# A change to a kernel

A Trainium2 kernel in raw Bass. Each change is traced through the code before it is run; then its result is given, and at the end why.

## The inputs

From the reference program:

~~~python
D_MODEL = 1024
BATCH = 1
SEQ = 256
DEPTH = 2
D_MIX = D_MODEL
HG_HEADS = 4
HG_DK = 128
HG_DV = 128
HG_W = HG_HEADS * HG_DV
HG_CHUNK = 64
NSA_HEADS = 8
NSA_KV_HEADS = 2
NSA_DH = 64
NSA_G = NSA_HEADS // NSA_KV_HEADS
NSA_W = NSA_HEADS * NSA_DH
KV_W = NSA_KV_HEADS * NSA_DH
CMP_BLOCK = 32
CMP_STRIDE = 16
CMP_HIDDEN = 128
SLC_BLOCK = 64
SLC_TOPK = 16
SLC_Q_BLOCK = 64
WINDOW = 512
Q_BLOCK = 128
FORCE_SCORE = 1e4
ROPE_THETA = 500000.0
ROPE_DIM = NSA_DH // 4
PLE_DIM = 256
RMS_EPS = 1e-6
IN_SPLITS = (HG_W,) * 5 + (NSA_W,) + (KV_W,) * 6 + (3 * NSA_HEADS, NSA_W)
IN_COLS = 5 * HG_W + NSA_W + 6 * KV_W + 3 * NSA_HEADS + NSA_W
N_EVEN = (DEPTH + 1) // 2
N_ODD = DEPTH // 2
LRU_WIDTH = D_MODEL // 2
LRU_HEADS = 8
LRU_HEAD_DIM = LRU_WIDTH // LRU_HEADS
LRU_CONV = 4
LRU_C = 8.0
LRU_MIN_RAD = 0.9
LRU_MAX_RAD = 0.999
SC_WIDTH = D_MODEL // 2
SC_CONV = 3
EVEN_IN = 2 * LRU_WIDTH + 3 * SC_WIDTH
SGU_WIDTH = D_MODEL // 2
SGU_HEADS = 8
CHUNK = 128
FOX_HEADS = 8
def setup_inputs(seed=0):
    out = dict(first_inputs(seed))
    for name, value in second_inputs(seed + 1).items():
        if name != "x":
            out[name + "_2"] = value
    return out
def setup_inputs(seed=0):
    import zlib
    import numpy as np
    out = dict(_drawn_inputs(seed))
    spreads = {}
    factors = {'hgrn_onorm_g': 4.602,
     'nsa_qnorm_g': 8.0,
     'nsa_knorm_g': 8.0,
     'cmp_pe': 4.902,
     'ple_norm_g': 5.378,
     'lru_ba_2': 8.0,
     'lru_bx_2': 5.257,
     'sgu_norm_2': 5.59,
     'fox_bf_2': 4.945,
     'sgu_b_2': 2.892}
    for name, (base, spread) in spreads.items():
        noise = np.random.default_rng([zlib.crc32(name.encode()), seed]).standard_normal(out[name].shape)
        drawn = base * np.exp(spread * noise) if base else spread * noise
        out[name] = __import__('jax').numpy.asarray(drawn.astype(out[name].dtype))
    for name, factor in factors.items():
        out[name] = (out[name] * factor).astype(out[name].dtype)
    return out
~~~

## The kernel

This version passes the check below. Parts that the changes do not touch are left out, as marked.

~~~python
from contextlib import ExitStack
import numpy as np
import concourse.bass as bass
from concourse import mybir
P = 128
T = 256
NT = T // P
D = 1024
ND = D // P
DEPTH = 2
HALF = 512
NH4 = HALF // P
# ... lines 13 to 21 left out
SLOTS = 3
# ... lines 23 to 29 left out
F32 = mybir.dt.float32
# ... lines 31 to 34 left out
LOG_EXP = "natural_log_exp_and_others"
EXP_TANH = "exp_and_others"
CONST_COLS = {}
def const_table():
# ... lines 39 to 56 stand in the diff
    parts += [("cmp_neg", ((1 - seen) * NEG).reshape(P, NT * 16)), ("cmp_seen", seen.reshape(P, NT * 16))]
    parts.append(("head16", (p[:, None] // 16 == np.arange(8)[None, :]).astype(float)))
    parts.append(("sum_of_four", (p[:, None] % 32 == np.arange(32)[None, :]).astype(float)))
    parts.append(("upper", (p[:, None] <= p[None, :]).astype(float)))
    parts.append(("causal_neg", np.where(p[None, :] > p[:, None], NEG, 0.0)))
    at = 0
    for name, a in parts:
        CONST_COLS[name] = (at, a.shape[1])
        at += a.shape[1]
    s, t = p[:, None] % BLK, np.arange(BLK)[None, :]
    levels = [s == t]
    for n in range(1, NBLK_LVL):
        h = 1 << (n - 1)
        levels.append((s // (2 * h) == t // (2 * h)) & (s % (2 * h) < h) & (t % (2 * h) >= h))
    masks = np.stack(levels, axis=1).astype(np.int32).reshape(P, NBLK_LVL * BLK)
    return np.concatenate([a for _, a in parts], axis=1).astype(np.float32), masks
const_table()
NCONST = max(a + n for a, n in CONST_COLS.values())
VEC_ROWS = [("norm_g", 16), ("ple_norm_g", 16), ("hgrn_lb", 8), ("hgrn_onorm_g", 2), ("nsa_qnorm_g", 2),
            ("nsa_knorm_g", 6), ("cmp_pe", 64), ("mix0_norm_2", 8), ("lru_conv_w_2", 16), ("lru_conv_b_2", 4),
# ... lines 77 to 117 left out
    def put(key, src, c0, n, split=True):
# ... lines 119 to 134 left out
LOADS, LOAD_NO, SPLIT_NO = panel_plan()
# ... lines 136 to 140 left out
def build(nc, a, out):
    fills = {}
    bank_fills = [0] * 8
    with ExitStack() as ctx:
# ... lines 145 to 147 left out
        def sem(name):
            if name not in sems:
                sems[name] = ctx.enter_context(nc.semaphore(name))
            return sems[name]
        PS = ctx.enter_context(nc.psum_tensor("ps", [P, 4096], F32))
        ps = [PS[:, 512 * b:512 * (b + 1)] for b in range(8)]
# ... lines 154 to 161 left out
        def v3(t, n, off=0):
            w = t.shape[1] - off
            return t[:, off:off + w].rearrange("p (n w) -> p n w", n=n)
# ... lines 165 to 180 left out
        GQ = sb("q_gain_scaled", 2)
# ... lines 182 to 189 left out
        SG = FLV = sb("gate_o", 1024)
        unscaled_at = nc.sbuf_base
        HZ = sb("gate_z", 1024)
        NZ = sb("nsa_z", 1024)
        QN = sb("q_nope", 1024)
# ... lines 195 to 197 left out
        QR = sb("q_rope", 1024)
# ... lines 199 to 201 left out
        KN = sb("k_normed", 512)
        UK = sb("k_rope_terms", 1024)
        KZ = sb("k_padded", 2048)
        first_low_at = nc.sbuf_base
        PB = sb("probs", 2 * 768)
# ... lines 207 to 210 left out
        PCT = sb("cmp_probs_t", 256)
# ... lines 212 to 224 left out
        ZR = sb("zeros", P)
        NT16 = sb("head_stats", 16)
        raw, high_slots, low_slots = ([t[:, s * PANEL:(s + 1) * PANEL] for s in range(SLOTS)] for t in (RAW, HI, LO))
        def const(name):
            at, n = CONST_COLS[name]
            return CN[:, at:at + n]
        def vec(name, n=0, m=1):
            at = VEC_AT[name] + n
            return VC[:, at:at + m]
        h3, xf3, sq3, xh3, xl3 = (v3(t, ND) for t in (H, XF, SQ, XH, XL))
        x_parts = XP[:, :].rearrange("p (s c t) -> p s c t", s=2, c=ND)
        ident = const("ident")
# ... lines 237 to 263 left out
        def full(eng, name):
            b, k = fills[name]
            eng.wait_ge(psum_full[b], k + 1)
        def free(name):
            return psum_free[fills[name][0]]
        def drained(eng, name):
            b, k = fills[name]
            eng.wait_ge(psum_free[b], k + 1)
        def bank(name):
            return ps[fills[name][0]]
# ... lines 274 to 276 left out
        for name, rows in VEC_ROWS:
# ... lines 278 to 282 left out
            while done_rows < rows:
                at = VEC_AT[name] + done_rows
                n = min(rows - done_rows, P - at % P)
                for c0 in ((0, 64) if wide64 else (0,)):
                    vec_dmas.append((at // P, at % P, n, c0, c0 + (64 if wide64 else P),
# ... lines 288 to 292 left out
        ident_landed, const_landed, masks_landed = sem("ident_landed"), sem("const_landed"), sem("level_masks_landed")
# ... lines 294 to 308 left out
        hg_ready = sem("hg_keys_ready")
        level_ready = sem("hg_level_ready")
        spread_ready = sem("decay_blocks_spread")
        qsq_ready, ksq_ready = sem("q_squares_ready"), sem("k_squares_ready")
# ... lines 313 to 319 stand in the diff
        kc_ready = sem("cmp_k_ready")
        cmp_shift_ready, cmp_exp_ready, cp_ready = (sem("cmp_shifted_ready"), sem("cmp_exp_ready"),
                                                    sem("cmp_probs_ready"))
# ... lines 323 to 340 left out
        glu = [v3(t, 4) for t in (SG, HZ)]
        ones, head_ones = const("ones"), const("head_ones")
# ... lines 343 to 364 left out
        def _(pe):
            last_done = [None]
            def begin(name, b):
                k = bank_fills[b]
                bank_fills[b] += 1
                fills[name] = (b, k)
                if k > 0:
                    pe.wait_ge(psum_free[b], k)
                return ps[b]
            def done(name, ins):
                order_of[name] = len(order_of)
                ins.then_inc(psum_full[fills[name][0]], 1)
                last_done[0] = name
# ... lines 378 to 400 left out
            def parts(key, nk=ND, n=256):
# ... lines 402 to 625 left out
            for l in range(DEPTH):
# ... lines 627 to 635 left out
                if l == 0:
                    pe.wait_ge(const_landed, 16)
# ... lines 638 to 699 left out
                product(f"kss_{l}", 4, 512, head_ones, UK[:, 0:512])
# ... lines 701 to 703 left out
                begin(f"hid4_{l}", 3)
# ... lines 705 to 711 left out
                done(f"hid4_{l}", ins)
                release(("cmp0", l))
                release(("cmp1", l))
                todo(("hidden_parts",))
                gate_chunk()
                drained(pe, f"hid4_{l}")
                begin(f"hid_{l}", 3)
                for kv in range(2):
                    ins = pe.matmul(ps[3][:, kv * 32:(kv + 1) * 32], HP[:, kv * P:(kv + 1) * P],
# ... lines 721 to 741 stand in the diff
                product(f"vc_{l}", 3, 64, HIDV[:, :], W2[:, P:P + 64])
                todo(("cmp_kv",))
                gate_chunk()
# ... lines 745 to 748 left out
                begin(f"cross_{l}", 7)
# ... lines 750 to 752 left out
                done(f"cross_{l}", ins)
# ... lines 754 to 761 left out
                for g in range(2):
                    begin(f"o{g}_{l}", 5 + g)
                    for j in range(2):
                        hd = 2 * g + j
                        v = [vh[:, n, hd * P:(hd + 1) * P] for n in range(NT)]
                        pe.matmul(ps[5 + g][:, j * T:j * T + P], v[0], ad[:, hd, 0, :], start=True, stop=True)
                        pe.matmul(ps[5 + g][:, j * T + P:(j + 1) * T], v[0], ac[:, hd, :], start=True, stop=False)
                        ins = pe.matmul(ps[5 + g][:, j * T + P:(j + 1) * T], v[1], ad[:, hd, 1, :],
# ... lines 770 to 775 stand in the diff
                for n in range(NT):
                    for j in range(4):
                        s = n * P + j * 32
                        ins = pe.matmul(ps[3][:, s:s + 32].rearrange("p (r c) -> p r c", r=2),
                                        QN[:, j * T + n * P:j * T + (n + 1) * P],
                                        v3(KCZ, 2)[:, :, (j // 2) * 16:(j // 2) * 16 + 16], start=True, stop=True)
                done(f"cs_{l}", ins)
                todo(("cmp_softmax",))
                pe.wait_ge(osq_ready, l + 1)
                for g in range(2):
# ... lines 786 to 793 stand in the diff
                def pair_scores(j):
                    scores_of_kinds(f"n{l}", j, QR[:, j * T:(j + 1) * T], kz[:, :, :, j // 2, :])
                    todo(("scores", j))
                masks(f"n{l}", 0)
# ... lines 798 to 801 left out
                begin(f"ct_{l}", 7)
                for n in range(NT):
                    ins = pe.transpose(ps[7][:, n * P:(n + 1) * P], SC[:, n * P:(n + 1) * P], ident)
                done(f"ct_{l}", ins)
                todo(("copy", "ct"))
                def weigh(u):
# ... lines 808 to 811 left out
                    if u % 4 == 0:
                        begin(f"on{u // 4}_{l}", 1)
                        for i in range(2):
                            pe.matmul(ps[1][:, i * T:(i + 1) * T], VCB[:, (j + i) * P:(j + i + 1) * P], PCT[:, :],
# ... lines 816 to 834 left out
                def turned(u):
                    turn(f"n{l}", u, pidx + u)
                    todo(("turned", u))
# ... lines 838 to 913 left out
            for l in range(DEPTH):
# ... lines 915 to 936 left out
                else:
# ... lines 938 to 1029 left out
                    def turned(u):
                        turn("f", u, pidx + u)
                        todo(("turned", u))
# ... lines 1033 to 1171 left out
        def _(act):
            steps = [0]
            def link(ins):
                steps[0] += 1
                ins.then_inc(act_step, 1)
                act.wait_ge(act_step, steps[0])
            def f(dst, src, func, **kw):
                return nc.scalar.activation(dst, src, func, **kw)
            def copy_out(name, dst, src):
                full(act, name)
                nc.scalar.copy(dst, src).then_inc(free(name), 1)
            def high_part(n, slot, size=PANEL, when=None, landed=None):
# ... lines 1184 to 1188 left out
                nc.scalar.copy(high_slots[slot][:, 0:size], raw[n % SLOTS][:, 0:size]).then_inc(high_ready, 1)
# ... lines 1190 to 1203 left out
            def input_high(nidx, chunks=range(ND)):
                for c in chunks:
                    act.wait_ge(xf_ready, 8 * nidx + c + 1)
                    nc.scalar.copy(xh3[:, c, :], xf3[:, c, :]).then_inc(xh_ready, 1)
            def mixed_high(m, names, quarters=range(4)):
                for g in quarters:
# ... lines 1210 to 1214 left out
                    nc.scalar.copy(high[:, g * 512:(g + 1) * 512], Y[:, g * 512:(g + 1) * 512]).then_inc(yh_ready, 1)
            def log_exp():
                nc.scalar.preload_act_table_set(LOG_EXP)
            def unscaled_high(nidx, g):
                for c in (2 * g, 2 * g + 1):
                    f(uh[c], h3[:, c, :], ACT.Identity, scale=vec(gains[nidx][0], gains[nidx][1] + c)).then_inc(uh_ready, 1)
# ... lines 1221 to 1234 left out
            def norm(nidx):
                full(act, f"ms{nidx}")
                f(RINV[:, :], bank(f"ms{nidx}")[:, 0:T], ACT.Ln, bias=EPSC[:, 0:1],
                  scale=1.0 / D).then_inc(free(f"ms{nidx}"), 1)
# ... lines 1239 to 1242 left out
            def head_rinv(names, dst, width, n):
                for j, name in enumerate(names):
                    full(act, name)
                    w = n // len(names)
                    f(dst[:, j * w:(j + 1) * w], bank(name)[:, 0:w], ACT.Ln, bias=EPSC[:, 0:1],
                      scale=1.0 / width).then_inc(free(name), 1)
                drained(act, names[-1])
                return f(dst, dst, ACT.Exp, scale=-0.5)
            def exps(tag, u, pidx):
                bb = pidx % 2
                act.wait_ge(nmax_ready, 4 * DEPTH + u + 1)
                act.wait_ge(*turned[pidx - 2])
                for r in range(2):
# ... lines 1256 to 1260 left out
                    ins.then_inc(free(name), 1)
            def exps_of_kind(tag, j, k, pair):
# ... lines 1263 to 1265 left out
                for n, name in ((1, "W"), (0, "D")):
                    for r in range(2):
# ... lines 1268 to 1270 left out
                        if k == 1:
                            ins.then_inc(free(f"{tag}{name}{r}_{j}"), 1)
# ... lines 1273 to 1283 left out
            turned = {}
# ... lines 1285 to 1287 left out
            for g in range(4):
                full(act, f"x{g}")
                for c in (2 * g, 2 * g + 1):
                    f(first_uh[c], bank(f"x{g}")[:, (c % 2) * T:(c % 2 + 1) * T], ACT.Identity,
                      scale=vec("norm_g", c)).then_inc(uh_ready, 1)
                if g == 0:
                    act.wait_ge(half_landed, 16)
                    nc.scalar.copy(high_slots[0][:, 0:PANEL // 2], raw[0][:, 0:PANEL // 2]).then_inc(half_high, 1)
                if g == 2:
                    act.wait_ge(panel_landed[0], 16)
                    nc.scalar.copy(high_slots[0][:, PANEL // 2:], raw[0][:, PANEL // 2:]).then_inc(high_ready, 1)
# ... lines 1299 to 1315 left out
            f(RINV[:, :], bank("ms0")[:, 0:T], ACT.Ln, bias=EPSC[:, 0:1], scale=1.0 / D).then_inc(free("ms0"), 1)
# ... lines 1317 to 1323 left out
            for l in range(DEPTH):
# ... lines 1325 to 1341 left out
                    copy_out(f"hi{n}_{l}", vh[:, n, :], bank(f"hi{n}_{l}")[:, :])
                    split_after(f"hi{n}_{l}")
                if l == 0:
# ... lines 1345 to 1352 stand in the diff
                for place, step, *arg in agenda[l]:
                    if step == "copy" and arg[0] in tanh_dest:
                        name = f"{arg[0]}_{l}"
                        copy_out(name, dest[arg[0]], bank(name)[:, :])
                        if arg[0] == "hz0":
# ... lines 1358 to 1360 left out
                        f(tanh_dest[arg[0]], dest[arg[0]], ACT.Tanh, scale=0.5).then_inc(gate_tanh_ready, 1)
                    elif step == "copy":
                        name, dst = f"{arg[0]}_{l}", dest[arg[0]]
                        copy_out(name, dst, bank(name)[:, 0:dst.shape[1]])
                        if arg[0] == "nq1":
                            drained(act, name)
                            f(SQ[:, 0:1024], QN[:, :], ACT.Square).then_inc(qsq_ready, 1)
                    elif step == "blocks":
                        name = f"kcvc_{l}"
                        full(act, name)
                        src = v3(bank(name), 2)
                        for g in range(2):
                            s = src[64 * g:64 * g + 64]
                            nc.scalar.copy(K2[0:64, :, g, :], s)
                            ins = nc.scalar.copy(K2[64:128, :, g, 0:T - 1], s[:, :, 1:T])
                        ins.then_inc(free(name), 1)
                    elif step == "k_square":
                        name = f"ks_{l}"
                        copy_out(name, KN[:, :], bank(name)[:, :])
                        drained(act, name)
                        f(UK[:, 0:512], KN[:, :], ACT.Square).then_inc(ksq_ready, 1)
                    elif step == "gates":
                        for n in range(NT):
                            name = f"vv{n}_{l}"
                            full(act, name)
                            nc.scalar.copy(vt[:, :, n, :], bank(name)[:, 0:2 * P].rearrange("p (k d) -> p k d", k=2))
                            f(gates[:, n, :], bank(name)[:, 2 * P:VV], ACT.Exp, scale=-1.0).then_inc(free(name), 1)
                    elif step == "q_norm":
                        head_rinv([f"qss{j}_{l}" for j in range(2)], HZ[:, :], 64, 1024).then_inc(q_rinv_ready, 1)
                    elif step == "k_norm":
                        head_rinv([f"kss_{l}"], UK[:, 512:1024], 64, 512).then_inc(k_rinv_ready, 1)
                    elif step == "hidden_parts":
                        copy_out(f"hid4_{l}", HP, bank(f"hid4_{l}")[:, 0:256])
                    elif step == "hidden":
# ... lines 1395 to 1408 stand in the diff
                            r = slice(BLK * c, BLK * (c + 1))
                            ins = nc.scalar.copy(v3(AD, 8)[r, :, r], v3(AB, 8)[r])
                        ins.then_inc(spread_ready, 1)
                    elif step == "cross":
                        copy_out(f"cross_{l}", AC[:, :], bank(f"cross_{l}")[:, :])
                    elif step == "cmp_kv":
# ... lines 1415 to 1420 left out
                            copy_out(f"o{g}_{l}", QP[:, g * 512:(g + 1) * 512], bank(f"o{g}_{l}")[:, :])
                        drained(act, f"o1_{l}")
                        f(SQ[:, 0:1024], QP[:, :], ACT.Square).then_inc(osq_ready, 1)
                    elif step == "kc_norm":
                        head_rinv([f"kcss_{l}"], SS[:, 64:96], 64, 32).then_inc(kc_rinv_ready, 1)
                    elif step == "o_norm":
                        act.wait_ge(rope_ready, l + 1)
                        head_rinv([f"oss{g}_{l}" for g in range(2)], UK[:, :], P, 1024).then_inc(o_rinv_ready, 1)
                    elif step == "cmp_softmax":
                        act.wait_ge(cmp_shift_ready, l + 1)
                        f(SC[:, :], SC[:, :], ACT.Exp).then_inc(cmp_exp_ready, 1)
                    elif step == "scores":
                        if arg[0] == 0:
                            for k in range(2):
                                exps_of_kind(f"n{l}", 0, k, 4 * l)
                    elif step == "turned":
                        u = arg[0]
# ... lines 1438 to 1440 left out
                    elif step == "gate_tanh":
                        drained(act, f"hgo0_{l}")
                        drained(act, f"hgo1_{l}")
                        f(SG[:, :], SG[:, :], ACT.Tanh, scale=0.5).then_inc(sig_ready, 1)
                    elif step == "mixed_high":
                        mixed_high(l, [f"on0_{l}"], (arg[0],))
# ... lines 1447 to 1453 stand in the diff
                split_after(f"wo_{l}_0")
                squares(nidx, lambda g: drained(act, f"wo_{l}_{g}"), lambda g: split_after(f"wo_{l}_{max(2 * g, 1)}") if g < 2 else None)
                def pp_out(g):
# ... lines 1457 to 1464 left out
                for g in range(4):
                    name = f"pg{g}_{l}"
                    s = slice(g * 512, (g + 1) * 512)
                    full(act, name)
                    f(Y[:, s], bank(name)[:, :], ACT.Sigmoid).then_inc(free(name), 1)
# ... lines 1470 to 1474 left out
            for l in range(DEPTH):
                if l == 0:
# ... lines 1477 to 1491 left out
                    for g in range(2):
                        full(act, f"ga{g}")
                        f(SG[:, g * 512:(g + 1) * 512], bank(f"ga{g}")[:, :],
                          ACT.Gelu_apprx_tanh).then_inc(free(f"ga{g}"), 1)
                        split_after(f"ga{g}")
                    for name, dst, bias in (("lr", HZ, "lru_ba_2"), ("li", NZ, "lru_bx_2")):
                        for g in range(2):
# ... lines 1499 to 1503 left out
                            ins.then_inc(free(f"{name}{g}"), 1)
# ... lines 1505 to 1514 left out
                    f(QR[:, :], QR[:, :], ACT.Sqrt).then_inc(act_part, 1)
# ... lines 1516 to 1533 left out
                else:
# ... lines 1535 to 1546 left out
                    for g in range(2):
# ... lines 1548 to 1550 left out
                        nc.scalar.copy(kz[64:128, g, 1, :, :], src[64:128]).then_inc(free(f"fk{g}"), 1)
# ... lines 1552 to 1556 left out
                    for place, step, *arg in agenda[DEPTH + l]:
# ... lines 1558 to 1567 left out
                        elif step == "zg":
                            for n in range(NT):
                                full(act, f"zg{n}")
                                f(QN[:, n * 512:(n + 1) * 512], bank(f"zg{n}")[:, :],
                                  ACT.Gelu_apprx_tanh).then_inc(free(f"zg{n}"), 1)
                            drained(act, "zg1")
                            f(NZ[:, :], QN[:, :], ACT.Square).then_inc(act_part, 1)
# ... lines 1575 to 1584 left out
                        elif step == "zu":
                            g = arg[0]
                            full(act, f"zu{g}")
                            f(SG[:, g * 512:(g + 1) * 512], bank(f"zu{g}")[:, :],
                              ACT.Gelu_apprx_tanh).then_inc(free(f"zu{g}"), 1)
# ... lines 1590 to 1623 left out
                def rounds(par, i):
                    act.wait_ge(gh_ready, i * 2 + (par - 1 + FF_ROUNDS * l))
                    for half in range(2):
# ... lines 1627 to 1629 left out
                        nc.scalar.copy(sums[par][:, s, :], up_halves[half][:, :, 0, :]).then_inc(half_out, 1)
# ... lines 1631 to 1636 left out
                def last_round(i):
                    act.wait_ge(gh_ready, FF_ROUNDS * (l + 1) - 1)
                    act.wait_ge(psum_full[0], up0[0] + FF_ROUNDS - 1)
                    nc.scalar.copy(sums[0][:, 0:2, :], up_halves[0][:, :, 0, :]).then_inc(half_out, 1)
# ... lines 1641 to 1646 left out
                    taps(0, i, 1, v3(ps[2], 2)).then_inc(taps_ready, 1)
# ... lines 1648 to 1652 left out
                def hidden_high(par, i):
                    act.wait_ge(gf_ready, 2 * i + (par + 1 + FF_ROUNDS * l))
                    nc.scalar.copy(gh3[par], hidden[par]).then_inc(gh_ready, 1)
# ... lines 1656 to 1685 left out
        def _(dve):
            steps = [0]
            V = nc.vector
            def step(ins):
                steps[0] += 1
                ins.then_inc(dve_step, 1)
            def settle():
                dve.wait_ge(dve_step, steps[0])
            def link(ins):
                step(ins)
                settle()
# ... lines 1697 to 1718 left out
            def scaled(dst, src, factor=None):
                dst, src = (t.rearrange("p (j t) -> p j t", j=2) for t in (dst, src))
# ... lines 1721 to 1724 left out
            def scale_out(name, dst, factor=None):
                full(dve, name)
                scaled(dst, bank(name)[:, :], factor).then_inc(free(name), 1)
# ... lines 1728 to 1782 left out
            def fold(nidx, g):
# ... lines 1784 to 1787 left out
                if g == (3 if nidx in gains else 2):
                    settle()
                    V.tensor_tensor(SQ[:, 0:T], SQ[:, 0:T], SQ[:, T:2 * T], ALU.add).then_inc(sq_folded, 1)
            def add_quarter(name, g):
                full(dve, name)
                s = slice(g * 512, (g + 1) * 512)
                V.tensor_tensor(H[:, s], H[:, s], bank(name)[:, :], ALU.add).then_inc(free(name), 1)
# ... lines 1795 to 1843 left out
            def residual_out(g):
                V.tensor_copy(H[:, g * 512:(g + 1) * 512], bank(f"x{g}")[:, :]).then_inc(free(f"x{g}"), 1)
# ... lines 1846 to 1864 left out
            for g in range((NVT + 3) // 4):
                drained(dve, f"vec{g}")
# ... lines 1867 to 1897 left out
            def bf16_tables():
                dve.wait_ge(const_landed, 16)
# ... lines 1900 to 1916 left out
            for l in range(DEPTH):
# ... lines 1918 to 1934 left out
                def level(n, g):
# ... lines 1936 to 1947 left out
                    elif n == NBLK_LVL:
# ... lines 1949 to 1952 left out
                        ins.then_inc(free(name), 1)
# ... lines 1954 to 1979 left out
                for place, kind, *arg in agenda[l]:
                    if kind == "level":
                        level(*arg)
                        if arg == [0, 1]:
                            split_low(place)
                    elif kind == "blocks":
                        drained(dve, f"kcvc_{l}")
                        pe3 = vec("cmp_pe", 32 * l, 32).rearrange("p (kv jj) -> p kv jj", kv=2)
                        V.memset(M2[:, :, :, :, NCMP:16], 0.0)
                        for kv in range(2):
                            for g in range(2):
                                src = K2[:, kv, g, 0:T].rearrange("p (c jj two) -> p jj c two", jj=8, two=2)
                                for hi in range(2):
                                    ins = V.tensor_tensor(
                                        M2[:, kv, 8 * hi:8 * hi + 8, g, 0:NCMP],
                                        src[:, :, hi:hi + NCMP, 0],
                                        pe3[:, kv, 8 * hi:8 * hi + 8].unsqueeze(2).to_broadcast([P, 8, NCMP]),
                                        ALU.add)
# ... lines 1998 to 2000 left out
                    elif kind == "gates":
                        split_low(place)
                        for n in range(NT):
                            drained(dve, f"vv{n}_{l}")
                        link(V.tensor_scalar(GT[:, :], GT[:, :], 1.0, None, ALU.add))
# ... lines 2006 to 2030 stand in the diff
                        link(V.reciprocal(SS[:, 0:64], SS[:, 0:64]))
                        V.tensor_tensor(HID[:, :], bank(f"hid_{l}")[:, 0:64], SS[:, 0:64],
                                        ALU.mult).then_inc(free(f"hid_{l}"), 1)
                        drained(dve, f"hid_{l}")
                        V.tensor_copy(HIDV[:, :].rearrange("p (g r c) -> p g r c", g=2, r=4),
                                      HID[:, 32:64].rearrange("p (g c) -> p g c", g=2).unsqueeze(2)
                                      .to_broadcast([P, 2, 4, 16])).then_inc(hidden_ready, 1)
                    elif kind == "cmp_kv":
                        full(dve, f"vc_{l}")
                        V.tensor_tensor(v3(VCB, 8), const("head16").unsqueeze(2).to_broadcast([P, 8, 64]),
                                        bank(f"vc_{l}")[:, 0:64].unsqueeze(1).to_broadcast([P, 8, 64]),
                                        ALU.mult).then_inc(free(f"vc_{l}"), 1)
                    elif kind == "kc_norm":
                        dve.wait_ge(kc_rinv_ready, l + 1)
                        for r in range(2):
                            h = slice(64 * r, 64 * r + 64)
                            ins = V.scalar_tensor_tensor(KCZ[h, 32 * r:32 * r + 32], KC[h, 0:32],
                                                         vec("nsa_knorm_g", 3 * l)[h, :], SS[h, 64:96],
                                                         ALU.mult, ALU.mult)
                        ins.then_inc(kc_ready, 1)
                    elif kind == "o_norm":
                        dve.wait_ge(o_rinv_ready, l + 1)
                        step(V.scalar_tensor_tensor(QP[:, :], QP[:, :], vec("hgrn_onorm_g", l), UK[:, :],
                                                    ALU.mult, ALU.mult))
                    elif kind == "cmp_softmax":
# ... lines 2056 to 2063 left out
                        V.tensor_tensor(s4, by_tile("cmp_neg"),
                                        bank(name)[:, 0:256].rearrange("p (n h c) -> p n h c", n=NT, h=8),
                                        ALU.add).then_inc(free(name), 1)
# ... lines 2067 to 2085 left out
                    elif kind == "on_half":
                        name = f"on0_{l}"
                        full(dve, name)
                        V.scalar_tensor_tensor(Y[:, 1024:1536], bank(name)[:, :], 0.5, NZ[:, 0:512],
                                               ALU.mult, ALU.mult).then_inc(free(name), 1)
                    elif kind == "mix":
                        s = slice(arg[0] * 512, (arg[0] + 1) * 512)
                        dve.wait_ge(gate_tanh_ready, 4 * l + arg[0] + 1)
# ... lines 2094 to 2098 left out
                    elif kind == "nsa_gate":
                        s = slice(arg[0] * 512, (arg[0] + 1) * 512)
                        dve.wait_ge(gate_tanh_ready, 4 * l + arg[0] + 3)
# ... lines 2102 to 2104 left out
                    elif kind == "on":
                        name = f"on1_{l}"
                        full(dve, name)
                        V.scalar_tensor_tensor(Y[:, 1536:2048], bank(name)[:, :], 0.5, NZ[:, 512:1024],
                                               ALU.mult, ALU.mult).then_inc(free(name), 1)
                        mixed_low(l, 3)
                    parts_out = (parts_out or kind == "hidden_parts") and kind != "cmp_kv"
# ... lines 2112 to 2126 left out
                for g in range(4):
# ... lines 2128 to 2131 left out
                    V.tensor_tensor(H[:, s], H[:, s], Y[:, s], ALU.add).then_inc(h_ready, 1)
# ... lines 2133 to 2141 left out
            for l in range(DEPTH):
                if l == 0:
# ... lines 2144 to 2191 left out
                    for g in range(2):
                        drained(dve, f"cp{g}")
                        full(dve, f"vb{g}")
                        V.tensor_tensor(QP[:, g * 512:(g + 1) * 512], bank(f"vb{g}")[:, :],
                                        KQ[:, g * 512:(g + 1) * 512], ALU.mult).then_inc(free(f"vb{g}"), 1)
# ... lines 2197 to 2205 left out
                    for g in range(2):
                        full(dve, f"bp{g}")
                        V.tensor_tensor(Y[:, 1024 + g * 512:1024 + (g + 1) * 512], bank(f"bp{g}")[:, :],
                                        AD[:, g * 512:(g + 1) * 512], ALU.mult).then_inc(free(f"bp{g}"), 1)
# ... lines 2210 to 2214 left out
                else:
# ... lines 2216 to 2236 left out
                    V.tensor_tensor(SC[0:8, :], SC[0:8, :], bank("fl")[32:40, 0:T], ALU.add).then_inc(free("fl"), 1)
# ... lines 2238 to 2253 left out
                    for place, kind, *arg in agenda[DEPTH + l]:
# ... lines 2255 to 2267 left out
                        elif kind == "zg":
                            dve.wait_ge(act_part, 6)
                            V.tensor_reduce(NT16[:, :], NZ[:, :].rearrange("p (q d) -> p q d", d=64), AX_X,
                                            ALU.add).then_inc(dve_part, 1)
                        elif kind == "wt":
                            for g in range(2):
                                full(dve, f"wt{g}")
                                V.tensor_tensor(AD[:, g * 512:(g + 1) * 512].rearrange("p (j t) -> p j t", j=4),
                                                v3(bank(f"wt{g}"), 4),
                                                const("upper").unsqueeze(1).to_broadcast([P, 4, P]),
                                                ALU.mult).then_inc(free(f"wt{g}"), 1)
                        elif kind in ("sg0", "sg1"):
# ... lines 2280 to 2290 left out
                            ins.then_inc(free(kind), 1)
                            if g == 1:
                                drained(dve, "sg1")
                                drained(dve, "zu1")
                                for i in range(2):
                                    s = slice(i * 512, (i + 1) * 512)
                                    V.tensor_tensor(Y[:, s], HZ[:, s], SG[:, s], ALU.mult).then_inc(yf_ready, 1)
                        elif kind == "fo":
                            g = arg[0]
                            full(dve, f"fo{g}")
                            V.tensor_copy(Y[:, 1024 + g * 512:1024 + (g + 1) * 512],
                                          bank(f"fo{g}")[:, :]).then_inc(free(f"fo{g}"), 1)
# ... lines 2303 to 2320 left out
                def add_half(par, i, half):
                    dve.wait_ge(half_out, 4 * i + (2 * par + half - 1 + N_HALVES * l))
                    s = sums[par][:, 2 * half:2 * half + 2, :]
                    V.tensor_tensor(s, s, up_halves[half][:, :, 1, :], ALU.add).then_inc(psum_free[2 * half], 1)
# ... lines 2325 to 2365 left out
                def last_round(i):
# ... lines 2367 to 2381 left out
                    tap(0, i, 1, 1, 2, v3(ps[2], 2)).then_inc(psum_free[2], 1)
# ... lines 2383 to 2398 left out
            for n in range(NT):
                b = fills[f"res{n}0"][0]
                dve.wait_ge(token_squares, n + 1)
                V.tensor_tensor(TS[:, 4 + n:5 + n], TS[:, 2 * n:2 * n + 1], TS[:, 2 * n + 1:2 * n + 2],
                                ALU.add).then_inc(token_squares_added, 1)
# ... lines 2404 to 2407 left out
                                           PS[:, 512 * b + h * w:512 * b + (h + 1) * w], TS[:, 4 + n:5 + n],
                                           FINAL[:, h * w:(h + 1) * w], ALU.mult, ALU.mult).then_inc(token_out, 1)
        @block.gpsimd
# ... lines 2411 to 2416 stand in the diff
                if n >= SLOTS:
                    key = LOADS[n - SLOTS][0]
                    if key in SPLIT_NO:
# ... lines 2420 to 2422 left out
            def load_panel(n):
# ... lines 2424 to 2434 left out
                parts = [(c0, cols)] if len(LOADS[n][0]) == 3 else pieces(name, c0, cols)
# ... lines 2436 to 2438 left out
                width, at = sum(m for _, m in parts), 0
                dst = raw[n % SLOTS][:, 0:nk * width].rearrange("p (k n) -> p k n", k=nk)
                for c, m in parts:
# ... lines 2442 to 2457 left out
            sp.dma_start(CN[:, 2 * P:], a["const_table"][:, 2 * P:]).then_inc(const_landed, 16)
# ... lines 2459 to 2462 left out
            def ffn(l):
                n0, q0 = LOAD_NO[("gate", l, 0)], SPLIT_NO[("gate", l, 0)]
                def round_loads(par, i):
                    for kind in range(3):
# ... lines 2467 to 2474 left out
                        dst = raw[n % SLOTS].rearrange("p (k n) -> p k n", k=ND if kind < 2 else 2)
                        sp.dma_start(dst, src).then_inc(panel_landed[n % SLOTS], 16)
# ... lines 2477 to 2482 left out
            for n, (key, *_) in enumerate(LOADS):
# ... lines 2484 to 2492 left out
                if name == "vb0":
                    sp.wait_ge(bd_zeroed, 1)
                    for at, w in ((0, "lru_wa_2"), (512, "lru_wx_2")):
                        src = a[w][0].rearrange("(c r) i j -> r i c j", r=2)
                        for r in range(2):
                            dst = PB[64 * r:64 * r + 64, at:at + 512].rearrange("p (c m) -> p c m", c=4)
                            sp.dma_start(dst[:, :, 64 * r:64 * r + 64], src[r]).then_inc(bd_landed, 16)
                if name == "fk0":
                    sp.dma_start(FINAL, a["final_norm_2"].unsqueeze(0).to_broadcast([P, D])).then_inc(gain_landed, 16)
                    sp.dma_start(PT[:, 0:1024].rearrange("p (h s) -> p h s", h=8),
                                 a["sgu_w_2"][0].rearrange("h t s -> t h s")).then_inc(sgu_landed, 16)
                    for h in range(8):
                        r, c = h % 2, h // 2
                        sp.dma_start(AC[64 * r:64 * r + 64, c * P:(c + 1) * P],
                                     a["sgu_b_2"][0, h:h + 1, :].to_broadcast([64, P])).then_inc(bt_landed, 16)
# ... lines 2508 to 2516 left out
def kernel(**inputs):
# ... lines 2518 to 2521 left out
    table, masks = const_table()
# ... lines 2523 to 2530 left out
~~~

## The check

Each version is built for the chip and then run in the instruction-level simulator with its race detector on. The run must end, and the outputs must be finite and agree with the reference within bounds. A version can fail by a data race, a semaphore race, a deadlock, NaN or inf, wrong values, a read of memory that it has not written, or a refusal by the build. The simulator fills memory that was never written with NaN and refuses most reads of bytes that still belong to an earlier tile. The race detector takes semaphore waits and drains, with what follows from them, as order. Queue order serves between TensorE's matmuls and transposes, except in the row-tile case below; on another engine it does not order a compute instruction's write after an earlier compute instruction's read, whatever the distance. It also counts as data races, when nothing orders them, two engines on one PSUM bank and 32-partition quadrant, reads included; two matmuls from different row tiles of one tiling mode into one bank and quadrant; and two Pool instructions in which different Q7 cores both read or both write the same 16 partitions, the cores being counted from each operand's start partition. A wait on an engine's compute instruction covers its earlier compute instructions. Most reads of SBUF or PSUM bytes last written under another tensor's name are refused, padding included.

## Change 1, to the kernel above

~~~diff
--- before.py
+++ after.py
@@ -39,18 +39,12 @@
     p = np.arange(P)
     parts = [("ident", np.eye(P)), ("ones", np.ones((P, P))),
              ("head_ones", (p[:, None] // 64 == p[None, :] // 64).astype(float))]
-    rot = np.zeros((P, P))
-    for h in (0, 64):
-        for d in range(8):
-            rot[h + 8 + d, h + d] = -1.0
-            rot[h + d, h + 8 + d] = 1.0
-    parts.append(("rot", rot))
     inv = (np.float32(500000.0) ** (-np.arange(0, 16, 2, dtype=np.float32) / np.float32(16))).astype(np.float32)
     ang = np.arange(T, dtype=np.float32)[None, :] * inv[:, None]
     cos, sin = np.ones((P, T)), np.zeros((P, T))
     for h in (0, 8, 64, 72):
         cos[h:h + 8] = np.cos(ang.astype(np.float32))
-        sin[h:h + 8] = np.sin(ang.astype(np.float32))
+        sin[h:h + 8] = np.sin(ang.astype(np.float32)) * (-1 if h % 64 else 1)
     parts += [("cos", cos), ("sin", sin)]
     t = p[:, None, None] + P * np.arange(NT)[None, :, None]
     seen = (16 * np.arange(16)[None, None, :] + 31 <= t).astype(float)
@@ -313,7 +307,10 @@
         kcsq_ready, osq_ready = sem("cmp_k_squares_ready"), sem("hg_o_squares_ready")
         q_rinv_ready, k_rinv_ready = sem("q_rinv_ready"), sem("k_rinv_ready")
         kc_rinv_ready, o_rinv_ready = sem("cmp_k_rinv_ready"), sem("hg_o_rinv_ready")
+        q_normed, k_normed = sem("q_normed"), sem("k_normed")
         rope_ready, k_rope_ready = sem("q_rope_terms_ready"), sem("k_rope_terms_ready")
+        q_turned, k_turned = sem("q_sine_terms_added"), sem("k_sine_terms_added")
+        kz_ready = sem("k_padded_ready")
         blocks_ready = sem("cmp_blocks_ready")
         gate_exp_ready, gates_ready = sem("gate_exp_ready"), sem("gates_ready")
         hid_exp_ready, hidden_ready = sem("cmp_hidden_exp_ready"), sem("cmp_hidden_ready")
@@ -721,21 +718,8 @@
                                     const("sum_of_four"), start=True, stop=True)
                 done(f"hid_{l}", ins)
                 todo(("hidden",))
-                pe.wait_ge(rope_ready, l + 1)
-                for j in range(2):
-                    begin(f"qr{j}_{l}", 1 + j)
-                    pe.matmul(ps[1 + j][:, :], ident, UW[:, j * 512:(j + 1) * 512], start=True, stop=False)
-                    done(f"qr{j}_{l}", pe.matmul(ps[1 + j][:, :], const("rot"),
-                                                 UW[:, 1024 + j * 512:1024 + (j + 1) * 512],
-                                                 start=False, stop=True))
-                    todo(("copy", f"qr{j}"))
                 some(2)
                 gate_chunk()
-                pe.wait_ge(k_rope_ready, l + 1)
-                begin(f"kr_{l}", 4)
-                pe.matmul(ps[4][:, :], ident, UK[:, 0:512], start=True, stop=False)
-                done(f"kr_{l}", pe.matmul(ps[4][:, :], const("rot"), UK[:, 512:1024], start=False, stop=True))
-                todo(("k_pad",))
                 pe.wait_ge(w2_landed, 48 * (l + 1))
                 pe.wait_ge(hidden_ready, l + 1)
                 product(f"kc_{l}", 5, 32, W2[:, 0:P], HID[:, 0:32])
@@ -770,6 +754,7 @@
                                         start=False, stop=True)
                     done(f"o{g}_{l}", ins)
                 todo(("o_square",))
+                todo(("k_pad",))
                 gate_chunk()
                 pe.wait_ge(kc_ready, l + 1)
                 begin(f"cs_{l}", 3)
@@ -786,8 +771,8 @@
                     product(f"oss{g}_{l}", 5 + g, 512, ones, SQ[:, g * 512:(g + 1) * 512])
                 todo(("o_norm",))
                 gate_chunk()
-                drained(pe, f"qr1_{l}")
-                drained(pe, f"kr_{l}")
+                pe.wait_ge(q_turned, 64 * (l + 1))
+                pe.wait_ge(kz_ready, l + 1)
                 for n in range(NT):
                     drained(pe, f"vv{n}_{l}")
                 pe.wait_ge(gates_ready, l + 1)
@@ -1345,8 +1330,7 @@
                     for m in range(DEPTH):
                         copy_out(f"p{m}", PTR[:, m * 512:(m + 1) * 512], bank(f"p{m}")[:, :])
                 log_exp()
-                dest = {"nq0": QN[:, 0:512], "nq1": QN[:, 512:1024], "qr0": QR[:, 0:512], "qr1": QR[:, 512:1024],
-                        "ct": PCT[:, :], "hgo0": SG[:, 0:512], "hgo1": SG[:, 512:1024],
+                dest = {"nq0": QN[:, 0:512], "nq1": QN[:, 512:1024], "ct": PCT[:, :], "hgo0": SG[:, 0:512], "hgo1": SG[:, 512:1024],
                         "hz0": HZ[:, 0:512], "hz1": HZ[:, 512:1024], "nz0": NZ[:, 0:512], "nz1": NZ[:, 512:1024]}
                 tanh_dest = {"hz0": FG[:, 0:512], "hz1": FG[:, 512:1024], "nz0": VH[:, 0:512], "nz1": VH[:, 512:1024]}
                 in_units = parts_out = kv_in = False
@@ -1395,14 +1379,13 @@
                         full(act, f"hid_{l}")
                         f(SS[:, 0:64], bank(f"hid_{l}")[:, 0:64], ACT.Exp, scale=-1.0).then_inc(hid_exp_ready, 1)
                     elif step == "k_pad":
-                        name = f"kr_{l}"
-                        full(act, name)
-                        src = v3(bank(name), 2)
+                        act.wait_ge(k_turned, 64 * (l + 1))
+                        src = UK[:, 0:512].rearrange("p (k t) -> p k t", k=2)
                         for g in range(2):
                             s = src[64 * g:64 * g + 64]
                             nc.scalar.copy(kz[0:64, :, 0, g, :], s)
                             ins = nc.scalar.copy(kz[64:128, :, 1, g, :], s)
-                        ins.then_inc(free(name), 1)
+                        ins.then_inc(kz_ready, 1)
                     elif step == "spread":
                         act.wait_ge(level_ready, 16 * l + 2 * NBLK_LVL)
                         for c in range(NBLK):
@@ -1447,7 +1430,7 @@
                     elif step == "on":
                         mixed_high(l, [f"on{g}_{l}" for g in range(2)], (3,))
                     in_units = (in_units or step == "scores") and step != "on"
-                    parts_out = (parts_out or step == "hidden_parts") and (step, *arg) != ("copy", "qr1")
+                    parts_out = (parts_out or step == "hidden_parts") and step != "cmp_kv"
                     kv_in = kv_in or step == "cmp_kv"
                     if not parts_out and (not in_units or step == "turned" and arg[0] % 2 == 1):
                         split_high(place, len(SPLIT_KEYS) if kv_in else SPLIT_NO[("hz1", l)])
@@ -2006,25 +1989,15 @@
                         V.reciprocal(GT[:, :], GT[:, :]).then_inc(gates_ready, 1)
                     elif kind == "q_norm":
                         dve.wait_ge(q_rinv_ready, l + 1)
-                        link(V.scalar_tensor_tensor(QN[:, :], QN[:, :], GQ[:, l:l + 1], HZ[:, :],
-                                                    ALU.mult, ALU.mult))
-                        qn4 = v3(QN, 4)
-                        for i, tab in enumerate(("cos", "sin")):
-                            ins = V.tensor_tensor(UW[:, i * 1024:(i + 1) * 1024].rearrange("p (j t) -> p j t", j=4),
-                                                  qn4, const(tab).unsqueeze(1).to_broadcast([P, 4, T]), ALU.mult)
-                        ins.then_inc(rope_ready, 1)
+                        V.scalar_tensor_tensor(QN[:, :], QN[:, :], GQ[:, l:l + 1], HZ[:, :],
+                                               ALU.mult, ALU.mult).then_inc(q_normed, 1)
                     elif kind == "k_norm":
                         dve.wait_ge(k_rinv_ready, l + 1)
                         for j in range(2):
                             s = slice(j * T, (j + 1) * T)
-                            step(V.scalar_tensor_tensor(KN[:, s], KN[:, s], vec("nsa_knorm_g", 3 * l + 1 + j),
-                                                        UK[:, 512 + j * T:512 + (j + 1) * T], ALU.mult, ALU.mult))
-                        settle()
-                        for i, tab in enumerate(("cos", "sin")):
-                            ins = V.tensor_tensor(UK[:, i * 512:(i + 1) * 512].rearrange("p (j t) -> p j t", j=2),
-                                                  v3(KN, 2), const(tab).unsqueeze(1).to_broadcast([P, 2, T]),
-                                                  ALU.mult)
-                        ins.then_inc(k_rope_ready, 1)
+                            ins = V.scalar_tensor_tensor(KN[:, s], KN[:, s], vec("nsa_knorm_g", 3 * l + 1 + j),
+                                                         UK[:, 512 + j * T:512 + (j + 1) * T], ALU.mult, ALU.mult)
+                        ins.then_inc(k_normed, 1)
                     elif kind == "hidden":
                         dve.wait_ge(hid_exp_ready, l + 1)
                         link(V.tensor_scalar(SS[:, 0:64], SS[:, 0:64], 1.0, None, ALU.add))
@@ -2411,6 +2384,25 @@
         def _(pool):
             for tile, r, n, c0, c1, src in vec_dmas[0::2]:
                 pool.dma_start(vrows[r:r + n, tile, c0:c1], src).then_inc(pool_vec_landed, 16)
+            def turned(terms, cosine, table, heads):
+                return nc.gpsimd.tensor_tensor(cosine.rearrange("p (j t) -> p j t", j=heads),
+                                               terms.rearrange("p (j t) -> p j t", j=heads),
+                                               const(table).unsqueeze(1).to_broadcast([P, heads, T]), ALU.mult)
+            half_rows = [(h + a, h + 8 - a) for h in (0, 64) for a in (0, 8)]
+            pool.wait_ge(const_landed, 16)
+            for l in range(DEPTH):
+                pool.wait_ge(q_normed, l + 1)
+                turned(QN[:, :], QR[:, :], "cos", 4)
+                turned(QN[:, :], UW[:, 1024:2048], "sin", 4).then_inc(rope_ready, 1)
+                pool.wait_ge(rope_ready, l + 1)
+                for src, dst in half_rows:
+                    pool.dma_start(QR[dst:dst + 8, :], UW[src:src + 8, 1024:2048], accum_op=ALU.add).then_inc(q_turned, 16)
+                pool.wait_ge(k_normed, l + 1)
+                turned(KN[:, :], UK[:, 0:512], "cos", 2)
+                turned(KN[:, :], UK[:, 512:1024], "sin", 2).then_inc(k_rope_ready, 1)
+                pool.wait_ge(k_rope_ready, l + 1)
+                for src, dst in half_rows:
+                    pool.dma_start(UK[dst:dst + 8, 0:512], UK[src:src + 8, 512:1024], accum_op=ALU.add).then_inc(k_turned, 16)
         @block.sync
         def _(sp):
             def slot_empty(n):
~~~

### Trace

1. The hunks in order:
- `const_table`: drops `rot` and puts a sign on `sin` rows.
- Semaphores: adds `q_normed`, `k_normed`, `q_turned`, `k_turned`, `kz_ready`.
- PE: removes `qr0`/`qr1` (banks 1, 2) and `kr` (bank 4), with the waits on `rope_ready` and `k_rope_ready`.
- PE: `k_pad` is queued after `o_square`.
- PE: the score gate waits for `q_turned` 64(l+1) and `kz_ready` l+1.
- ACT: `dest` loses `qr0`/`qr1`; `k_pad` reads `UK[:, 0:512]`; `parts_out` ends at `cmp_kv`.
- DVE: `q_norm` and `k_norm` only normalise.
- Pool: forms cosine and sine products, then issues accumulating DMAs into QR and UK.

2. Signs. The old `rot` was the stationary operand, so output row h+d took minus row h+8+d, and row h+8+d took plus row h+d. The new `sin` rows have `h % 64` equal to 0, 8, 0, 8, giving +, -, +, - for h = 0, 8, 64, 72. `half_rows` is (0,8), (8,0), (64,72), (72,64). Row 0 carries +sin into row 8, and row 8 carries -sin into row 0. The other rows have cosine 1 and no transfer. The rotation is the same.

3. Constants. Do the tables land before Pool reads them? `ident` and `ones` fill columns 0 to 255, `head_ones` 256 to 383, and `cos` starts at 384. The printed load `CN[:, 2 * P:]` increments `const_landed` by 16, and Pool waits for 16. NCONST is computed from the shorter table. Closed.

4. Legality of the Pool work. Both products have SBUF operands of 128 partitions starting at 0, so each core keeps its own partitions. The Trainium skill's DMA page ties accumulation during DMA to the GpSimd queue, which is the issuer here. Each destination is eight rows of contiguous fp32, with no repeated element, and the four destinations are disjoint.

5. Pool ordering. The sine product increments `rope_ready`; Pool waits for l+1 and only then issues. That wait covers the cosine product before it, so both QR and `UW[:, 1024:2048]` are complete. The K side does the same with `k_rope_ready`. Every byte that a DMA reads was written under its own name by these instructions.

6. Semaphore counts. Four DMAs of 16 give 64 in layer 0 and 128 in layer 1. PE waits for 64 and then 128 on `q_turned`; ACT waits likewise on `k_turned`. Can a layer 1 increment fill layer 0's count? Layer 1 DMAs need `q_normed` or `k_normed` at 2, which follow layer 1 projections, after PE passed both score-gate waits. No mixing of layers.

7. QN and the removed PE wait. The `cs` matmuls read QN. They wait for `kc_ready`, incremented by DVE in `kc_norm`, whose chain needs `hidden_ready`. If `q_norm` precedes those on DVE, as its old wait before `kc` implies, QN is covered. Pool only reads QN, alongside PE reads, and later layers follow `q_turned`.

8. PE had waited for `rope_ready` before the following `gate_chunk`. The ACT copies of `hz0` and `hz1` write HZ, which DVE reads in `q_norm`. Is that read still ordered? `hidden_ready` supplies the order for any copy completed after it. Which product the intervening chunk completes is in left-out lines, so this place stays undecided.

9. Splits. ACT now resumes after `cmp_kv`, where DVE already resumed. The later high part starves nothing visible. Pool needs only DVE increments, and DVE does not wait on Pool. No cycle appears.

10. UK before the products. PE reads the squares in `UK[:, 0:512]`; `k_rinv_ready` follows `kss` being full. DVE then reads `UK[:, 512:1024]` and increments `k_normed`, after which Pool overwrites both halves. Those two reuses are ordered.

11. UK after the products. `k_pad` waits for `k_turned` and makes four ACT copies out of `UK[:, 0:512]`; the last increments `kz_ready`. ACT then runs `o_norm`: `head_rinv([...], UK[:, :], P, 1024)`, whose first Ln writes `UK[:, 0:512]`. What orders that write after the ACT reads? Queue order does not serve on ACT for a write after a read. Formerly the reader was PE, and `full(act, kr)` proved it finished.

12. Candidates for that edge, layer 0:
- `act.wait_ge(rope_ready, 1)` is a Pool increment from before `q_turned`.
- `full(act, "oss0_0")` follows `osq_ready` 1, produced by `o_square`, before `k_pad`.
- Bank 5's previous fill is freed by the `o0` copy, also in `o_square`.
- `cmp_shift_ready` comes from DVE after `cs`; PE gated `cs` on `kc_ready`, and bank 3 had been freed by DVE's `vc` product.
- `kz_ready` is waited for only by PE, after `todo(("o_norm",))` and after the `oss` products.
- The `drained` inside `head_rinv` stands behind the Ln writes.

None covers the four copies. Layer 1 has the same chain.

13. One further candidate is the `gate_chunk` between `k_pad` and `cs`. If it completed an `hz` product, a wait before its Tanh could cover the copies. Its contents are left out, so that edge is not shown.

14. Weighing. The rotation, counts, legality and Pool ordering hold. The place most likely to fail is ACT's overwrite of UK in `o_norm` after ACT's own reads in `k_pad`, with no printed semaphore between them; HZ is a weaker second. The race detector would be expected to report the UK pair in layer 0, unless the unseen gate work supplies the order. The forecast is a data race, with considerable doubt.

Verdict before the run: it fails with a data race (chance of passing: 50 in 100).

### Result

The version failed with a data race.

~~~text
RaceCondition: Single-core race (core 0)
WRITE(k_rope_terms) without proper synchronization with prior op READ(k_rope_terms) which is Activation instruction #90, but this WRITE is only synchronized with Activation instructions through #88.
Prior Instruction I-6875 : ACT TensorCopy out=[dt.float32@k_padded_set+131584:[[2048, 64], [1024, 2], [1, 256]]] in=[dt.float32@k_rope_terms_set:[[1024, 64], [1, 512]]] 
Current Instruction I-6882 : ACT Activation wait:S[psum_full5]>=7 out=[dt.float32@k_rope_terms_set:[[1024, 128], [1, 512]]] in=[dt.float32@ps_set+2560:[[4096, 128], [1, 512]], dt.float32@eps_set:[[2, 128], [1, 1]], 0.0078125, 0] func=ActivationFunctionType.Ln  update:S[psum_free5]++1
~~~

## Trying a fix

Steps 11 and 12 found this: current I-6882 is `o_norm`'s first Ln, writing `UK[:, 0:512]` behind `psum_full5` at 7. Prior I-6875, Activation #90, is the `g = 0`, `kz[64:128, :, 1, g, :]` copy in `k_pad`; the write is synchronized only through #88.

~~~diff
--- before.py
+++ after.py
@@ -1409,4 +1409,5 @@
                     elif step == "o_norm":
                         act.wait_ge(rope_ready, l + 1)
+                        act.wait_ge(kz_ready, l + 1)
                         head_rinv([f"oss{g}_{l}" for g in range(2)], UK[:, :], P, 1024).then_inc(o_rinv_ready, 1)
                     elif step == "cmp_softmax":
~~~

The last `k_pad` copy increments `kz_ready` once per layer, and waiting for it on ACT covers all four copies before either Ln writes UK. `k_pad` is queued before `o_norm`, so ACT waits only for its own earlier work and no cycle or miscount arises. What remains is a later fault hidden by this stop: a reuse of UW, QR or HZ in left-out lines, or layer 1. That keeps some doubt. Chance of passing: 77 in 100.

The patched version passed the check.

The run confirms the wait on `kz_ready` in both layers under the check; it was not run on a chip. The patch cures the fault: the last copy's completion now precedes the Ln writes. The kept `rope_ready` wait is redundant, since `k_turned` already follows it on Pool. The forecast's hidden later fault did not appear.

## Why change 1 failed

The check's rule decides: queue order outside TensorE does not order a compute instruction's write after an earlier compute instruction's read. Before the change PE read UK for `kr`, and `full(act, name)` proved that read complete.

On a chip harm is unclear: the Trainium skill's PSUM page calls the ScalarE queue strict FIFO, but its ScalarE page has back-to-back ACTIVATEs overlapping by about 93 ns, and no run here tries a later write against an earlier read on the chip.

The trace in hindsight. The forecast was right, by the reported pair. Steps 11 and 12 decided it, and they hold. Step 9's sentence that Pool needs only DVE increments is too wide: Pool also waits for `const_landed`, which a load on the sync queue raises, and for its own `rope_ready` and `k_rope_ready`; the patched run ended, so no deadlock came of it. Steps 7, 8, 9 and 13 rested wholly or partly on left-out lines. The message settles step 13 for this pair: the unseen `gate_chunk` gave no edge to the copy it names. The patched version keeps the HZ arrangement of step 8, so the check finds no fault there; that says nothing about a chip.

To carry over. When a change moves a buffer's read to the engine that later overwrites it, and that engine is not TensorE, look for an explicit drain or a wait before the overwrite that implies the read's completion: a wait on the read itself, on a later compute instruction of its engine, or on something that follows either. The wait that proved the former reader finished does not by itself cover the new one.
